# A change to a kernel

A Trainium2 kernel in Tile. Each change is traced through the code before it is run; then its result is given, and at the end why.

## The inputs

From the reference program:

~~~python
D_MODEL = 1024
BATCH = 1
SEQ = 1024
DEPTH = 1
GRID_W = 64
MEM_LEN = 256
ML_HEADS = 4
ML_WIDTH = D_MODEL // 2
ML_DIM = ML_WIDTH // ML_HEADS
ML_CHUNK = 128
NA_HEADS = 8
NA_WIDTH = D_MODEL - ML_WIDTH
NA_DIM = NA_WIDTH // NA_HEADS
NA_ROWS = 8
NA_COLS = 16
XA_HEADS = 4
XA_DIM = D_MODEL // XA_HEADS
D_FF = 128 * ((8 * D_MODEL // 3 + 127) // 128)
IN_COLS = 4 * ML_WIDTH + 4 * ML_HEADS + 3 * NA_WIDTH
DN_ALPHA = (2.0 * DEPTH) ** 0.25
DN_BETA = (8.0 * DEPTH) ** -0.25
LN_EPS = 1e-5
kernel_name = "hybrid_mlstm_natten_encoder"
_drawn_inputs = setup_inputs
def setup_inputs(seed: int = 0) -> dict:
    key = jax.random.key(seed)
    ks = jax.random.split(key, 28)
    L = DEPTH
    nrm = lambda k, shape: jax.random.normal(k, shape, jnp.float32)
    fb = jnp.linspace(3.0, 6.0, ML_HEADS, dtype=jnp.float32)
    f_fwd = 4 * ML_WIDTH + ML_HEADS
    f_bwd = 4 * ML_WIDTH + 3 * ML_HEADS
    b_in = 0.02 * nrm(ks[5], (L, IN_COLS))
    b_in = b_in.at[:, f_fwd:f_fwd + ML_HEADS].add(fb).at[:, f_bwd:f_bwd + ML_HEADS].add(fb)
    return {
        'x': nrm(ks[0], (BATCH, SEQ, D_MODEL)),
        'mem': nrm(ks[1], (BATCH, MEM_LEN, D_MODEL)),
        'ln_in_w': 1.0 + 0.02 * nrm(ks[2], (D_MODEL,)),
        'ln_in_b': 0.02 * nrm(ks[3], (D_MODEL,)),
        'w_in': nrm(ks[4], (L, D_MODEL, IN_COLS)) * D_MODEL ** -0.5,
        'b_in': b_in,
        'ml_norm_w': 1.0 + 0.02 * nrm(ks[6], (L, ML_WIDTH)),
        'na_rpb': 0.02 * nrm(ks[7], (L, NA_HEADS, 2 * NA_ROWS - 1, 2 * NA_COLS - 1)),
        'w_mix_out': nrm(ks[8], (L, D_MODEL, D_MODEL)) * (D_MODEL ** -0.5 * DN_BETA),
        'b_mix_out': 0.02 * nrm(ks[9], (L, D_MODEL)),
        'ln1_w': 1.0 + 0.02 * nrm(ks[10], (L, D_MODEL)),
        'ln1_b': 0.02 * nrm(ks[11], (L, D_MODEL)),
        'w_xq': nrm(ks[12], (L, D_MODEL, D_MODEL)) * D_MODEL ** -0.5,
        'w_xkv': nrm(ks[13], (L, D_MODEL, 2 * D_MODEL)) * D_MODEL ** -0.5,
        'w_xo': nrm(ks[14], (L, D_MODEL, D_MODEL)) * (D_MODEL ** -0.5 * DN_BETA),
        'b_xo': 0.02 * nrm(ks[15], (L, D_MODEL)),
        'ln2_w': 1.0 + 0.02 * nrm(ks[16], (L, D_MODEL)),
        'ln2_b': 0.02 * nrm(ks[17], (L, D_MODEL)),
        'w_up': nrm(ks[18], (L, D_MODEL, 2 * D_FF)) * D_MODEL ** -0.5,
        'b_up': 0.02 * nrm(ks[19], (L, 2 * D_FF)),
        'w_dw': nrm(ks[20], (L, 3, 2 * D_FF)) * 3.0 ** -0.5,
        'b_dw': 0.02 * nrm(ks[21], (L, 2 * D_FF)),
        'w_down': nrm(ks[22], (L, D_FF, D_MODEL)) * (D_FF ** -0.5 * DN_BETA),
        'b_down': 0.02 * nrm(ks[23], (L, D_MODEL)),
        'ln3_w': 1.0 + 0.02 * nrm(ks[24], (L, D_MODEL)),
        'ln3_b': 0.02 * nrm(ks[25], (L, D_MODEL)),
    }
def setup_inputs(seed=0):
    import zlib
    import numpy as np
    out = dict(_drawn_inputs(seed))
    spreads = {}
    factors = {'ml_norm_w': 21.518,
     'na_rpb': 171.859,
     'b_mix_out': 11.62,
     'ln1_w': 2.793,
     'ln1_b': 2.737,
     'b_xo': 3.286,
     'ln2_w': 2.724,
     'ln2_b': 2.698,
     'b_up': 6.462,
     'b_dw': 6.243,
     'b_down': 13.011,
     'ln3_w': 23.203,
     'ln3_b': 22.851}
    for name, (base, spread) in spreads.items():
        noise = np.random.default_rng([zlib.crc32(name.encode()), seed]).standard_normal(out[name].shape)
        drawn = base * np.exp(spread * noise) if base else spread * noise
        out[name] = jnp.asarray(drawn.astype(out[name].dtype))
    for name, factor in factors.items():
        out[name] = (out[name] * factor).astype(out[name].dtype)
    return out
~~~

## The kernel

This version passes the check below. Parts that the changes do not touch are left out, as marked.

~~~python
from contextlib import ExitStack, nullcontext
from functools import partial
import concourse.bass as bass
import concourse.tile as tile
from concourse import mybir
from concourse._compat import with_exitstack
F32 = mybir.dt.float32
F32R = mybir.dt.float32r
BF = mybir.dt.bfloat16
AF = mybir.ActivationFunctionType
OP = mybir.AluOpType
PSUM = bass.MemoryType.PSUM
D = 1024
SEQ = 1024
MEM = 256
NT = 8
FF = 2816
NFF = FF // 128
ALPHA = 2.0 ** 0.25
EPS = 1e-5
WP = 1088
BIG = 1e30
def mix(tc, anchor, main, total, fill, ftotal, lag, start=None):
    done = fdone = 0.0
    anchor[0] = start
    names = []
    more = True
    for cost in main:
        done += cost
        names.append(anchor[0])
        at = names[-1 - lag] if len(names) > lag else None
        while more and fdone / ftotal < done / total and at is not None:
            with tc.issue_after(at.ins):
                c = next(fill, None)
            if c is None:
                more = False
            else:
                fdone += c
    run(fill)
def run(gen):
    for _ in gen:
        pass
@with_exitstack
def encoder(ctx, tc, I, out, dbg=None):
    nc = tc.nc
    V, A, G, T, S = nc.vector, nc.scalar, nc.gpsimd, nc.tensor, nc.sync
    dbg = dbg or {}
    anchor = [None]
    def bcast_row(ap, n, off=0):
        return bass.AP(tensor=ap.tensor, offset=ap.offset + off, ap=[[0, 128], [1, n]])
    consts = ctx.enter_context(tc.tile_pool(name="consts", bufs=1, reuse_waits="tile"))
    vecs = ctx.enter_context(tc.tile_pool(name="vecs", bufs=1, reuse_waits="tile"))
    wp = ctx.enter_context(tc.tile_pool(name="weights", bufs=1, reuse_waits="tile"))
    xp = ctx.enter_context(tc.tile_pool(name="acts", bufs=1, reuse_waits="tile"))
    dram = ctx.enter_context(tc.tile_pool(name="scratch", bufs=1, space=bass.MemoryType.DRAM))
    pp = ctx.enter_context(tc.tile_pool(name="psum", bufs=1, space=PSUM))
    NB = {"X": 2, "Y": 3, "Z": 1, "tp": 2}
    SET = dict(tk="X", cl="X", xk="X", xv="X", st="X", stb="Y", rb="Y", s="Y", G="Z", num="Y", o="X", S="Y", xq="X", pv="X",
               fill="Z", fill2="ZX", out="XXYYYZ", z="XXYYYZ", dn=["tp"])
    turn = {}
    def bank(name):
        turn[name] = turn.get(name, -1) + 1
        tag = SET[name][turn[name] % len(SET[name])]
        return pp.tile([128, 512], F32, name=name, tag=tag, bufs=NB[tag])
    def tbank():
        return pp.tile([128, 512], F32, name="tp", tag="tp", bufs=2).rearrange("p (k t) -> p k t", k=4)
    def dscratch(name, shape):
        return dram.tile(shape, F32, name=name)
# ... lines 69 to 80 left out
    ident = consts.tile([128, 128], F32, name="ident")
    G.memset(ident, 0.0)
    G.affine_select(ident, ident, pattern=[[-1, 128]], compare_op=OP.not_equal, fill=1.0, base=0,
                    channel_multiplier=1)
    mhalf = consts.tile([128, 4], F32, name="mhalf")
    V.memset(mhalf, -0.5)
    bcol = consts.tile([128, 16], F32, name="bcol")
    S.dma_start(bcol, I["b_col"])
    def vec(i, name):
        t = vecs.tile([128, D], F32, name=f"vec{i}", tag=f"vec{i}")
        S.dma_start(t, bcast_row(I[name], D))
        return t
    def wload(src, a, b, eng=None, raw=None):
        n = a * b
        if raw is None:
            raw = wp.tile([128, WP], F32, name="wraw", tag="wraw", bufs=2)
        hi = wp.tile([128, WP], F32R, name="whi", tag="whi", bufs=5)
        lo = wp.tile([128, WP], F32R, name="wlo", tag="wlo", bufs=5)
        r3 = raw[:, :n]
        S.dma_start(r3, src)
        A.activation(hi[:, :n], r3, AF.Copy)
        (eng or G).tensor_tensor(lo[:, :n], r3, hi[:, :n].bitcast(F32), OP.subtract)
        return (hi[:, :n].rearrange("p (a b) -> p a b", a=a), lo[:, :n].rearrange("p (a b) -> p a b", a=a))
    class Stream:
        def __init__(self, items, ahead, eng=(None,)):
            self.items, self.ahead, self.eng, self.got, self.n = items, ahead, eng, {}, 0
        def get(self, i):
            while self.n < min(len(self.items), i + 1 + self.ahead):
                self.got[self.n] = wload(*self.items[self.n], self.eng[self.n % len(self.eng)])
                self.n += 1
            return self.got.pop(i)
    def slot(tag):
        return (xp.tile([128, 4096], F32R, name=tag + "h", tag=tag + "h"),
                xp.tile([128, 4096], F32R, name=tag + "l", tag=tag + "l"))
    def half_view(s):
        return tuple(t.rearrange("p (k t) -> p k t", k=8) for t in s)
    def mm3(ps, lh, ll, rh, rl, first, last):
        T.matmul(ps, lh, rh, start=first, stop=False)
        T.matmul(ps, lh, rl, start=False, stop=False)
        return T.matmul(ps, ll, rh, start=False, stop=last)
    def split(hi, lo, src, scale=None):
        if scale is None:
            A.activation(hi, src, AF.Copy)
            V.tensor_tensor(lo, src, hi.bitcast(F32), OP.subtract)
    def ln_tile(r, w_t, b_t, small, late=False, hold=None):
        st = small.tile([128, 2, 6], F32, name="lnst", bufs=3)
# ... lines 127 to 129 left out
        mv = small.tile([128, 2], F32, name="lnmv", bufs=3)
        V.bn_aggr(mv, st)
        rs = small.tile([128, 2], F32, name="lnrs", bufs=3)
# ... lines 133 to 143 left out
    def to_T(h, dst, tt):
        dh, dl = dst[tt // 4]
        o = (tt % 4) * 128
        for q in range(2):
            pt = tbank()
            for k in range(4):
                T.transpose(pt[:, k, :], h[:, (4 * q + k) * 128:(4 * q + k + 1) * 128], ident)
            split(dh[:, 4 * q:4 * q + 4, o:o + 128], dl[:, 4 * q:4 * q + 4, o:o + 128], pt)
    with ExitStack() as ca:
        yml = None
        with ExitStack() as cm:
            ml = cm.enter_context(tc.tile_pool(name="ml", bufs=1, reuse_waits="tile"))
            Vh = [ml.tile([128, 4, 4, 129], F32, name=f"V{i}") for i in range(2)]
            smallA = cm.enter_context(tc.tile_pool(name="smallA", bufs=1, reuse_waits="tile"))
            gates = ml.tile([128, NT, 16], F32, name="gates")
            for v_ in Vh:
                V.memset(v_[:, :, :, 128:129], 1.0)
            def Vc(c):
                return Vh[c // 4][:, c % 4]
            x1, x2 = slot("X1"), slot("X2")
            xT = [half_view(x1), half_view(x2)]
            def tok(k, tt):
                h, l = xT[tt // 4]
                o = (tt % 4) * 128
                return h[:, k, o:o + 128], l[:, k, o:o + 128]
            with ExitStack() as c1:
                w1 = c1.enter_context(tc.tile_pool(name="w1", bufs=1, reuse_waits="tile"))
                ones = smallA.tile([128, 128], F32, name="ones")
# ... lines 172 to 178 left out
                def tok_chunk(c, tt, w):
# ... lines 180 to 192 left out
                    else:
                        e = w1.tile([128, 256], F32, name="ev", tag="ev", bufs=3)
# ... lines 195 to 203 left out
                def load_x(tt):
                    xs[tt] = w1.tile([128, D], F32, name="x", tag="x", bufs=4)
                    S.dma_start(xs[tt], I["x"][tt * 128:(tt + 1) * 128, :])
# ... lines 207 to 210 left out
                btok = w1.tile([128, 1552], F32, name="btok")
                S.dma_start(btok, bcast_row(I["b_tok"], 1552))
                w1_ = [ws.get(2), ws.get(3)]
                mlw = w1.tile([128, 512], F32, name="mlw")
                for tt in range(NT):
                    if tt + 2 < NT:
                        load_x(tt + 2)
                    if tt == 4:
                        S.dma_start(mlw, bcast_row(I["ml_norm_w"], 512))
                    x = xs[tt]
                    ln_tile(x, lnw, lnb, smallA, late=tt < 3)
# ... lines 222 to 235 left out
            mw = cm.enter_context(tc.tile_pool(name="mw", bufs=1, reuse_waits="tile"))
            qk = [[mw.tile([128, 4, 512], F32, name=f"{n}{i}") for n in "qk"] for i in range(2)]
            def qc(c):
                o = (c % 4) * 128
                return qk[c // 4][0][:, :, o:o + 128]
            def kc(c):
                o = (c % 4) * 128
                return qk[c // 4][1][:, :, o:o + 128]
            triU = smallA.tile([128, 128], F32, name="triU", tag="triU")
            triL = smallA.tile([128, 128], F32, name="triL", tag="triL")
# ... lines 246 to 249 left out
            def s64(name):
                return smallA.tile([128, 64], F32, name=name)
            a_sb, g_sb, ekw, dec, dmin = (s64(n) for n in ("a_sb", "g_sb", "ekw", "dec", "dmin"))
            def gate_gen():
# ... lines 254 to 256 left out
                def dv(t, d):
                    return t[:, d * 32:(d + 1) * 32].rearrange("p (c h) -> p c h", c=8)
# ... lines 259 to 271 left out
                aend = smallA.tile([1, 64], F32, name="aend")
# ... lines 273 to 279 left out
                cx = [smallA.tile([64, 256], F32, name=f"cx{i}") for i in range(2)]
# ... lines 281 to 284 left out
                for s in (1, 2, 4, 8, 16, 32, 64):
                    a_, b_ = cx[cur], cx[1 - cur]
                    V.tensor_tensor(b_[0:32, 64:192], a_[0:32, 64:192], a_[0:32, 64 - s:192 - s], OP.max)
                    V.tensor_tensor(b_[32:64, 64:192], a_[32:64, 64:192], a_[32:64, 64 + s:192 + s], OP.max)
                    cur = 1 - cur
                cmx = cx[cur]
                gm = smallA.tile([64, 1], F32, name="gm")
# ... lines 292 to 296 left out
                rows = smallA.tile([1, 3, 64], F32, name="rows")
# ... lines 298 to 300 left out
                def jv(ap, j):
                    v = bass.AP(tensor=ap.tensor, offset=ap.offset + j * 4, ap=[ap.ap[0], [60 - 8 * j, 2], [1, 4]])
                    return v
# ... lines 304 to 312 left out
                mcol = smallA.tile([64, 1], F32, name="mcol")
                V.tensor_copy(mcol, pb[:64, 128:129])
                Mr = smallA.tile([128, 128], F32, name="Mr", tag="triU")[:64]
                V.tensor_scalar(Mr, cmx[:, 64:192], mcol, None, op0=OP.max)
                S.dma_start(mrow_d, Mr)
                ir = smallA.tile([128, 128], F32, name="ir", tag="triL")[:64]
# ... lines 319 to 331 left out
            def k_weighted(c, d):
                pt = tbank()
                for h in range(4):
                    T.transpose(pt[:, h, :], kc(c)[:, h, :], ident)
                kw = mw.tile([128, 4, 128], F32, name="kw", tag="kw", bufs=2)
                for h in range(4):
                    k = d * 32 + c * 4 + h
                    A.activation(kw[:, h, :], pt[:, h, :], AF.Copy, scale=ekw[:, k:k + 1])
                return kw
            def state(c, d, kw, prev, new, name):
                for hp in range(2):
                    ps = bank(name)[:, :258].rearrange("p (h e) -> p h e", h=2)
                    for i in range(2):
                        anchor[0] = T.matmul(ps[:, i, :], kw[:, 2 * hp + i, :], Vc(c)[:, 2 * hp + i, :], start=True,
                                             stop=True)
                    for i in range(2):
# ... lines 348 to 355 left out
            def Cb(c, h):
                b = 4 * c + h
                return cbt[b // 7][:, b % 7 * 129:b % 7 * 129 + 129]
            def back_gen():
                for i in range(3):
                    cbt.append(vecs.tile([128, D], F32, name=f"vec{i}", tag=f"vec{i}"))
                cbt.append(mw.tile([128, 903], F32, name="cb3"))
                for c in range(7, 0, -1):
                    kw = k_weighted(c, 1)
                    yield
                    state(c, 1, kw, partial(Cb, c) if c < 7 else None, partial(Cb, c - 1), "stb")
                    yield
            pre = {}
            def prep(c):
                cs = slice(c * 128, (c + 1) * 128)
                mo = mw.tile([128, 512], F32, name="mo", tag="mo", bufs=2)
                Ev, Qv = (wp.tile([128, WP], F32R, name=t_, tag=t_, bufs=5).bitcast(F32)[:, :1024].rearrange(
                    "p (d h t) -> p d h t", d=2, h=4) for t_ in ("whi", "wlo"))
                Es, Qs = [], []
                for d in range(2):
                    k0 = d * 32 + c * 4
                    E = Ev[:, d]
                    S.dma_start(E, bcast_row(mrow_d, 512, k0 * 128).rearrange("p (h t) -> p h t", h=4))
                    for h in range(4):
                        A.activation(E[:, h, :], E[:, h, :], AF.Exp, scale=-1.0,
# ... lines 381 to 386 left out
                    if (d == 0 and c > 0) or (d == 1 and c < 7):
                        q2 = Qv[:, d]
                        S.dma_start(q2, bcast_row(irow_d, 512, k0 * 128).rearrange("p (h t) -> p h t", h=4))
                        G.tensor_tensor(q2, q2, qc(c), OP.mult)
                    Qs.append(q2)
                S.dma_start(mo, mo_d[cs, :])
                pre[c] = mo, Es, Qs
            def gram(c):
                pg_ = bank("G").rearrange("p (h t) -> p h t", h=4)
                for h in range(4):
                    T.matmul(pg_[:, h, :], kc(c)[:, h, :], qc(c)[:, h, :], start=True, stop=True)
                for E in pre[c][1]:
                    V.tensor_tensor(E, E, pg_, OP.mult)
            colw = Stream([(I["w_col"][i], 8, 128) for i in range(16)], 2)
            bsc = smallA.tile([128, 16], F32, name="bsc")
            sml = 128.0 ** -0.5
            V.tensor_copy(bsc, bcol)
            V.tensor_scalar(bsc[:, 4:8], bcol[:, 4:8], sml, None, op0=OP.mult)
            V.tensor_scalar(bsc[:, 8:12], bcol[:, 8:12], -0.125, None, op0=OP.mult)
            gg = gate_gen()
            bg = back_gen()
            next(gg)
            wc = {}
            n = 0
            todo = [(i, hf) for i in range(14) for hf in range(2)] + [(14, 1), (15, 1), (14, 0), (15, 0)]
            for i, hf in todo:
                    if i not in wc:
                        wc[i] = colw.get(i)
                    wh, wl = wc[i]
                    next(gg, None)
                    if n >= 17:
                        next(bg, None)
                    if n == 30:
                        prep(0)
                        gram(0)
                    n += 1
                    ps = bank("cl")
                    for k in range(8):
                        mm3(ps, wh[:, k, :], wl[:, k, :], xT[hf][0][:, k, :], xT[hf][1][:, k, :], k == 0, k == 7)
                    b = bsc[:, i:i + 1]
                    ts = slice(hf * 512, hf * 512 + 512)
                    if i < 4:
                        V.tensor_scalar(qk[hf][0][:, i, :], ps, b, None, op0=OP.add)
                    elif i < 8:
                        V.tensor_scalar(qk[hf][1][:, i - 4, :], ps, sml, b, op0=OP.mult, op1=OP.add)
                    else:
                        e = mw.tile([128, 512], F32, name="ev2", tag="ev2", bufs=2)
                        if i < 12:
                            V.tensor_scalar(e, ps, -0.125, b, op0=OP.mult, op1=OP.add)
                        else:
                            V.tensor_scalar(e, ps, b, None, op0=OP.add)
                        S.dma_start(nqk_d[i - 8, :, ts], e)
            yml = tuple(t.rearrange("p (k t) -> p k t", k=4) for t in slot("X1"))
            x2b = slot("X2")
            oraw = [x2b[0].bitcast(F32)[:, i * D:(i + 1) * D] for i in range(4)]
            memT_h = x2b[1][:, 0:2048].rearrange("p (k t) -> p k t", k=8)
            memT_l = x2b[1][:, 2048:4096].rearrange("p (k t) -> p k t", k=8)
            def mem_gen():
                for q in range(2):
                    raw = wp.tile([128, WP], F32, name="wraw", tag="wraw", bufs=2)
                    S.dma_start(raw[:, :1024], I["memT"][:, q * 1024:(q + 1) * 1024])
                    A.activation(x2b[1][:, q * 1024:(q + 1) * 1024], raw[:, :1024], AF.Copy)
                    V.tensor_tensor(x2b[1][:, 2048 + q * 1024:2048 + (q + 1) * 1024], raw[:, :1024],
                                    x2b[1][:, q * 1024:(q + 1) * 1024].bitcast(F32), OP.subtract)
                items = [(I["w_xk"][i], 8, 128) for i in range(8)]
                items += [(I["w_xv"][c, kh], 4, 256) for c in range(4) for kh in range(2)]
                ws = Stream(items, 2, (V, None))
                yield 0
                for i in range(8):
                    wh, wl = ws.get(i)
                    ps = bank("xk")[:, :256]
                    for k in range(8):
                        mm3(ps, wh[:, k, :], wl[:, k, :], memT_h[:, k, :], memT_l[:, k, :], k == 0, k == 7)
                    e = mw.tile([128, 512], F32, name="ev2", tag="ev2", bufs=2)
                    A.activation(e[:, :256], ps, AF.Copy)
                    S.dma_start(xk_d[i], e[:, :256])
                    yield 1
                for c in range(4):
                    w = [ws.get(8 + 2 * c), ws.get(9 + 2 * c)]
                    for mt in range(2):
                        ps = bank("xv")[:, :256]
                        for k in range(8):
                            wh, wl = w[k // 4]
                            mm3(ps, memT_h[:, k, mt * 128:(mt + 1) * 128], memT_l[:, k, mt * 128:(mt + 1) * 128],
                                wh[:, k % 4, :], wl[:, k % 4, :], k == 0, k == 7)
                        e = mw.tile([128, 512], F32, name="ev2", tag="ev2", bufs=2)
                        A.activation(e[:, :256], ps, AF.Copy)
                        S.dma_start(xv_d[mt * 128:(mt + 1) * 128, c * 256:(c + 1) * 256], e[:, :256])
                        yield 1
            def ml_gen():
                Cf = None
                kw = k_weighted(0, 0)
                for c in range(NT):
                    cs = slice(c * 128, (c + 1) * 128)
                    mo, Es, Qs = pre.pop(c)
                    if c < 7:
                        prep(c + 1)
                    yield 0
                    hm = mw.tile([128, 4, 128], F32, name="hm", tag="hm", bufs=2)
                    for d in range(2):
                        k0 = d * 32 + c * 4
                        Cs = Cf if d == 0 else partial(Cb, c)
                        for hp in range(2):
                            ps = bank("num")[:, :258].rearrange("p (h e) -> p h e", h=2)
                            for i in range(2):
                                h = 2 * hp + i
                                T.matmul(ps[:, i, :], Es[d][:, h, :], Vc(c)[:, h, :], start=True, stop=Qs[d] is None)
                                if Qs[d] is not None:
                                    anchor[0] = T.matmul(ps[:, i, :], Qs[d][:, h, :], Cs(h), start=False,
                                                         stop=True)
                            dn = mw.tile([128, 2], F32, name="dn", bufs=4)
                            V.scalar_tensor_tensor(dn, ps[:, :, 128], -1.0, dmin[:, k0 + 2 * hp:k0 + 2 * hp + 2],
                                                   op0=OP.mult, op1=OP.max)
                            V.tensor_tensor(dn, ps[:, :, 128], dn, OP.max)
                            V.reciprocal(dn, dn)
                            for i in range(2):
                                h = 2 * hp + i
                                if d == 0:
                                    A.activation(hm[:, h, :], ps[:, i, :128], AF.Copy, scale=dn[:, i:i + 1])
                                else:
                                    V.scalar_tensor_tensor(hm[:, h, :], ps[:, i, :128], dn[:, i:i + 1], hm[:, h, :],
                                                           op0=OP.mult, op1=OP.add)
                        yield 1.8
                    if c < 7:
                        Ct = mw.tile([128, 4, 129], F32, name="Cf", tag="Cf", bufs=2)
                        Cn = partial(lambda t_, h: t_[:, h, :], Ct)
                        state(c, 0, kw, Cf, Cn, "st")
                        Cf = Cn
                        gram(c + 1)
                        kw = k_weighted(c + 1, 0) if c < 6 else None
                    yield 2.3
                    st = mw.tile([128, 4, 6], F32, name="hst", bufs=2)
                    mv = mw.tile([128, 4, 2], F32, name="hmv", bufs=2)
                    for h in range(4):
                        V.bn_stats(st[:, h, :], hm[:, h, :])
                    for h in range(4):
                        V.bn_aggr(mv[:, h, :], st[:, h, :])
                    rs = mw.tile([128, 4], F32, name="hrs", bufs=2)
                    V.tensor_scalar(rs, mv[:, :, 1], EPS, None, op0=OP.add)
                    G.tensor_tensor(rs, rs, mhalf, OP.pow)
                    nb = mw.tile([128, 4], F32, name="hnb", bufs=2)
                    V.scalar_tensor_tensor(nb, mv[:, :, 0], -1.0, rs, op0=OP.mult, op1=OP.mult)
                    for h in range(4):
                        A.activation(hm[:, h, :], hm[:, h, :], AF.Identity, scale=rs[:, h:h + 1], bias=nb[:, h:h + 1])
                    V.tensor_tensor(hm, hm, mo.rearrange("p (h t) -> p h t", h=4), OP.mult)
                    pt = tbank()
                    for h in range(4):
                        T.transpose(pt[:, h, :], hm[:, h, :], ident)
                    split(yml[0][:, :, cs], yml[1][:, :, cs], pt)
                    yield 0.5
            mg = mem_gen()
            next(mg)
            mix(tc, anchor, ml_gen(), 48.3, mg, 14.5, 0)
        def out_w(wname, k0, engs=(None,) * 4, raws=(None,) * 4):
            return [wload(I[wname][(k0 + k) * 128:(k0 + k + 1) * 128, :], 1, 1024, engs[k], raws[k])
                    for k in range(4)]
        def out_half(w, y, res, dst, work, name, after=None, bias=None, rbufs=3, early=False):
            rs = {}
            def load_r(tt):
                if tt == 0 and early:
                    rs[tt] = wp.tile([128, WP], F32, name="wraw", tag="wraw", bufs=2)[:, :D]
                else:
                    rs[tt] = work.tile([128, D], F32, name="r", tag="r", bufs=rbufs)
                S.dma_start(rs[tt], res[tt * 128:(tt + 1) * 128, :])
            load_r(0)
            yield 0
            for tt in range(NT):
                if tt + 1 < NT:
                    load_r(tt + 1)
                r = rs.pop(tt)
                for ch in range(2):
                    ps = bank(name)
                    for k in range(4):
                        yh, yl = y(k, tt)
                        wh, wl = w[k]
                        cc = slice(ch * 512, ch * 512 + 512)
                        mm3(ps, yh, yl, wh[:, 0, cc], wl[:, 0, cc], k == 0, k == 3)
                    rc = r[:, ch * 512:ch * 512 + 512]
                    if bias is not None:
                        V.scalar_tensor_tensor(rc, rc, ALPHA, ps, op0=OP.mult, op1=OP.add)
                    else:
                        V.tensor_tensor(rc, ps, rc, OP.add)
                    yield 1
                if bias is not None:
                    G.tensor_tensor(r, r, bias, OP.add)
                if dst is not None:
                    S.dma_start(dst[tt * 128:(tt + 1) * 128, :], r)
                if after is not None:
                    yield from after(tt, r)
        wA = out_w("w_mix_out", 0, (V, None, V, None), oraw)
        yna = tuple(t.rearrange("p (k t) -> p k t", k=4) for t in slot("X2"))
        with ExitStack() as cn:
            nw = cn.enter_context(tc.tile_pool(name="nw", bufs=1, reuse_waits="tile"))
            masks = vecs.tile([128, D], F32, name="vec0", tag="vec0").bitcast(BF)[:, :1920]
            G.dma_start(masks, I["na_mask"])
            mo_ = {}
            o = 0
            for ct in range(3):
                for R in (8, 12):
                    mo_[ct, R] = masks[:, o:o + R * 32].rearrange("p (r c) -> p r c", c=32)
                    o += R * 32
            tabs = {}
            def tab_tiles(ct):
                for rt, R in ((0, 8), (1, 12), (3, 8)):
                    tabs[ct, rt] = nw.tile([128, R, 32], F32, name=f"tb{ct}_{rt}")
            def q_tiles(i):
                return tuple(nw.tile([128, 4, 128], F32R, name=f"qs{n}{i}") for n in "hl")
            tab_tiles(0)
            qs = [q_tiles(0)]
            tab_tiles(1)
            wide1 = nw.tile([128, 12, 48], F32, name="wide")
            tab_tiles(2)
            qs += [q_tiles(1), q_tiles(2)]
            for n_, w_, b_ in (("qr", 1024, 2), ("kr", 1024, 2), ("kh", 512, 2), ("kl", 512, 2), ("r", 1024, 2)):
                nw.tile([128, w_], F32, name=n_, tag=n_, bufs=b_)
            for a_, b_ in qs:
                V.memset(a_.bitcast(F32), 0.0)
                V.memset(b_.bitcast(F32), 0.0)
            CB = [0, 8, 24, 32]
            def na_gen():
                n = 0
                for p in range(4):
                    if p % 2:
                        wide = wide1
                    else:
                        wide = vecs.tile([128, D], F32, name="vec1", tag="vec1")[:, :576].rearrange(
                            "p (r c) -> p r c", r=12)
                    S.dma_start(wide, I["na_wide"][p])
                    if p == 0:
                        qr = vecs.tile([128, D], F32, name="vec2", tag="vec2").rearrange("p (r c) -> p r c", c=64)
                        kr = wp.tile([128, WP], F32, name="wraw", tag="wraw", bufs=2)[:, :D].rearrange(
                            "p (r c) -> p r c", c=64)
                    else:
                        qr = nw.tile([128, 16, 64], F32, name="qr", tag="qr", bufs=2)
                        kr = nw.tile([128, 16, 64], F32, name="kr", tag="kr", bufs=2)
                    S.dma_start(qr, nqk_d[p].rearrange("p (r c) -> p r c", c=64))
                    S.dma_start(kr, nqk_d[4 + p].rearrange("p (r c) -> p r c", c=64))
                    for cb in range(4):
                        ct = (0, 1, 1, 2)[cb]
                        k0 = CB[cb]
                        if cb != 2:
                            for rt, R, dk0 in ((0, 8, 4), (1, 12, 0), (3, 8, 0)):
                                tb = tabs[ct, rt]
                                x0 = (16, 8, 0)[ct]
                                G.tensor_tensor(tb, mo_[ct, R], wide[:, dk0:dk0 + R, x0:x0 + 32], OP.subtract)
                        qh, ql = qs[n % 3]
                        n += 1
                        for h in range(2):
                            hs = slice(h * 64, h * 64 + 64)
                            src = qr[hs, :, cb * 16:cb * 16 + 16].rearrange("p (g r) c -> p g r c", r=4)
                            oh = qh[hs, :, h * 64:h * 64 + 64].rearrange("p g (r c) -> p g r c", c=16)
                            ol = ql[hs, :, h * 64:h * 64 + 64].rearrange("p g (r c) -> p g r c", c=16)
                            A.activation(oh, src, AF.Copy)
                            (V if n < 3 else G).tensor_tensor(ol, src, oh.bitcast(F32), OP.subtract)
                        kh = nw.tile([128, 16, 32], F32R, name="kh", tag="kh", bufs=2)
                        kl = nw.tile([128, 16, 32], F32R, name="kl", tag="kl", bufs=2)
                        A.activation(kh, kr[:, :, k0:k0 + 32], AF.Copy)
                        (V if n < 3 else G).tensor_tensor(kl, kr[:, :, k0:k0 + 32], kh.bitcast(F32), OP.subtract)
                        vt = nw.tile([128, 4, 128], F32, name="vt", tag="vt", bufs=3)
                        for g in range(4):
                            S.dma_start(vt[:, g, :],
                                        bass.AP(tensor=nv_d.tensor, offset=nv_d.offset + (g * 256 + k0) * 512 + p * 128,
                                                ap=[[64 * 512, 4], [512, 32], [1, 128]]))
                        po = bank("o").rearrange("p (g t) -> p g t", g=4)
                        for g in range(4):
                            r0, R, rt = ((0, 8, 0), (0, 12, 1), (4, 12, 1), (8, 8, 3))[g]
                            nk = R * 32
                            ps = bank("S")[:, :nk]
                            mm3(ps, qh[:, g, :], ql[:, g, :], kh[:, r0:r0 + R, :].rearrange("p r c -> p (r c)"),
                                kl[:, r0:r0 + R, :].rearrange("p r c -> p (r c)"), True, True)
                            P = nw.tile([128, 384], F32, name="P", tag="P", bufs=5)
                            mn = nw.tile([128, 2], F32, name="mn", bufs=6)
                            V.tensor_tensor_reduce(P[:, :nk], ps, tabs[ct, rt].rearrange("p r c -> p (r c)"), 1.0, BIG,
                                                   OP.add, OP.min, mn[:, 0:1])
                            A.activation(P[:, :nk], P[:, :nk], AF.Exp, scale=-1.0, bias=mn[:, 0:1],
                                         accum_out=mn[:, 1:2])
                            V.reciprocal(mn[:, 1:2], mn[:, 1:2])
                            V.tensor_scalar(P[:, :nk], P[:, :nk], mn[:, 1:2], None, op0=OP.mult)
                            yield 1
                            nb = R // 4
                            pt = tbank()
                            for b in range(nb):
                                T.transpose(pt[:, b, :], P[:, b * 128:(b + 1) * 128], ident)
                            PT = nw.tile([128, 3, 128], F32, name="PT", tag="PT", bufs=3)
                            A.activation(PT[:, :nb, :], pt[:, :nb, :], AF.Copy)
                            for b in range(nb):
                                anchor[0] = T.matmul(po[:, g, :], vt[:, r0 // 4 + b, :], PT[:, b, :], start=b == 0,
                                                     stop=b == nb - 1)
                            yield 1
                        for h in range(2):
                            hs = slice(h * 64, h * 64 + 64)
                            src = po[hs, :, h * 64:h * 64 + 64].rearrange("p g (r c) -> p g r c", c=16)
                            oh = yna[0][hs, p, :].rearrange("p (g r c) -> p g r c", r=4, c=64)[:, :, :, cb * 16:cb * 16 + 16]
                            ol = yna[1][hs, p, :].rearrange("p (g r c) -> p g r c", r=4, c=64)[:, :, :, cb * 16:cb * 16 + 16]
                            split(oh, ol, src)
            def ylk(y):
                return lambda k, tt: (y[0][:, k, tt * 128:(tt + 1) * 128], y[1][:, k, tt * 128:(tt + 1) * 128])
            wB = []
            bmo = nw.tile([128, D], F32, name="bmo")
            def out_a():
                yield from out_half(wA, ylk(yml), h0_d, part0_d, nw,
                                    "fill", bias=bmo, rbufs=2, early=True)
                wB.extend(out_w("w_mix_out", 4, (V, None, V, None)))
            oa = out_a()
            for _ in range(3):
                next(oa)
            S.dma_start(bmo, bcast_row(I["b_mix_out"], D))
            mix(tc, anchor, na_gen(), 128.0, oa, 14.0, 0)
    if "yml" in dbg:
        S.dma_start(dbg["yml"], yml[0].bitcast(F32))
        S.dma_start(dbg["yna"], yna[0].bitcast(F32))
        S.dma_start(dbg["ymll"], yml[1].bitcast(F32))
        S.dma_start(dbg["ynal"], yna[1].bitcast(F32))
    with ExitStack() as cb_:
        yp = cb_.enter_context(tc.tile_pool(name="yp", bufs=1, reuse_waits="tile"))
        small = cb_.enter_context(tc.tile_pool(name="smallB", bufs=1, reuse_waits="tile"))
        LAG = 3
        def slotY():
            return (yp.tile([128, 4096], F32R, name="Yh", tag="Yh"), yp.tile([128, 4096], F32R, name="Yl", tag="Yl"))
        with ExitStack() as cB:
            wk = cB.enter_context(tc.tile_pool(name="wkB", bufs=1, reuse_waits="tile"))
            h1 = [half_view(slot("X1")), half_view(slotY())]
            lw, lb = vec(0, "ln1_w"), vec(1, "ln1_b")
            rq = []
            holds = []
            def after1(tt, r):
                holds.append(ln_tile(r, lw, lb, small, hold=holds[-1] if holds else None))
                S.dma_start(h1_d[tt * 128:(tt + 1) * 128, :], r)
                rq.append((tt, r))
                if len(rq) > LAG:
                    t_, r_ = rq.pop(0)
                    to_T(r_, h1, t_)
                yield 1
            run(out_half(wB, ylk(yna), part0_d, None, wk, "out", after1, rbufs=7))
            if "h1" in dbg:
                for i in range(2):
                    S.dma_start(dbg["h1"][i], h1[i][0].bitcast(F32))
                    S.dma_start(dbg["h1l"][i], h1[i][1].bitcast(F32))
            qsl = [half_view(slot("X2")), None]
            xqw = Stream([(I["w_xq"][i % 8], 8, 128) for i in range(16)], 2)
            def xq_gen():
                for n in range(16):
                    hf, i = n // 8, n % 8
                    if n == 8:
                        qsl[1] = half_view(slot("X1"))
                    wh, wl = xqw.get(n)
                    ps = bank("xq" if n < XQ0 else "fill2")
                    for k in range(8):
                        a = mm3(ps, wh[:, k, :], wl[:, k, :], h1[hf][0][:, k, :], h1[hf][1][:, k, :], k == 0, k == 7)
                    if n < XQ0:
                        anchor[0] = a
                    qh, ql = qsl[hf][0][:, i, :], qsl[hf][1][:, i, :]
                    A.activation(qh, ps, AF.Copy, scale=-1.0 / 16.0)
                    V.scalar_tensor_tensor(ql, ps, -1.0 / 16.0, qh.bitcast(F32), op0=OP.mult, op1=OP.subtract)
                    yield 1
            XQ0 = 4
            xg = xq_gen()
            for i in range(XQ0):
                if i > 0:
                    t_, r_ = rq.pop(0)
                    to_T(r_, h1, t_)
                next(xg)
        with ExitStack() as cC:
            wk = cC.enter_context(tc.tile_pool(name="wkC", bufs=1, reuse_waits="tile"))
            kvs = {}
            def load_kv(h):
                raw = wk.tile([128, 1024], F32, name="kvr", tag="kvr")
                kr, vr = (raw[:, i * 512:i * 512 + 512].rearrange("p (a m) -> p a m", a=2) for i in range(2))
                t = [wk.tile([128, 2, 256], F32R, name=n, tag=n, bufs=2) for n in ("kh", "kl", "vh", "vl")]
                S.dma_start(kr, xk_d[2 * h:2 * h + 2].rearrange("a p m -> p a m"))
                S.dma_start(vr, xv_d[:, h * 256:(h + 1) * 256].rearrange("(a p) m -> p a m", p=128))
                for s, a, b in ((kr, t[0], t[1]), (vr, t[2], t[3])):
                    A.activation(a, s, AF.Copy)
                    G.tensor_tensor(b, s, a.bitcast(F32), OP.subtract)
                kvs[h] = t
            def attn(order):
                for h, hf in order:
                    kh, kl, vh, vl = kvs[h]
                    qh, ql = qsl[hf]
                    PTh = wk.tile([128, 2, 512], F32R, name="PTh", tag="PTh", bufs=2)
                    PTl = wk.tile([128, 2, 512], F32R, name="PTl", tag="PTl", bufs=2)
                    for tt in range(4):
                        t0 = slice(tt * 128, tt * 128 + 128)
                        ps = bank("S")[:, :256]
                        for kk in range(2):
                            mm3(ps, qh[:, 2 * h + kk, t0], ql[:, 2 * h + kk, t0], kh[:, kk, :], kl[:, kk, :],
                                kk == 0, kk == 1)
                        mn = small.tile([128, 2], F32, name="mn", bufs=6)
                        V.tensor_reduce(mn[:, 0:1], ps, axis=mybir.AxisListType.X, op=OP.min)
                        P = wk.tile([128, 256], F32, name="P", tag="P", bufs=3)
                        A.activation(P, ps, AF.Exp, scale=-1.0, bias=mn[:, 0:1], accum_out=mn[:, 1:2])
                        V.reciprocal(mn[:, 1:2], mn[:, 1:2])
                        V.tensor_scalar(P, P, mn[:, 1:2], None, op0=OP.mult)
                        pt = tbank()
                        for b in range(2):
                            T.transpose(pt[:, b, :], P[:, b * 128:(b + 1) * 128], ident)
                        split(PTh[:, :, t0], PTl[:, :, t0], pt[:, 0:2, :])
                        yield 1
                    for dd in range(2):
                        ps = bank("pv")
                        for b in range(2):
                            ds_ = slice(dd * 128, dd * 128 + 128)
                            anchor[0] = mm3(ps, vh[:, b, ds_], vl[:, b, ds_], PTh[:, b, :], PTl[:, b, :], b == 0, b == 1)
                        split(qh[:, 2 * h + dd, :], ql[:, 2 * h + dd, :], ps)
                        yield 1
                    if hf == 1 and h < 2:
                        load_kv(h + 2)
            def okT(k0):
                def f(k, tt):
                    o = (tt % 4) * 128
                    return tuple(t[:, k0 + k, o:o + 128] for t in qsl[tt // 4])
                return f
            load_kv(0)
            load_kv(1)
            mix(tc, anchor, attn([(0, 0), (1, 0)]), 12.0, xg, 14.0, 0, anchor[0])
            wD = []
            def out_c():
                yield from out_half(out_w("w_xo", 0, (V, None, V, None)), okT(0), h1_d, part1_d, wk, "fill2",
                                    bias=vec(2, "b_xo"), rbufs=2)
                wD.extend(out_w("w_xo", 4, (V, None, V, None)))
            mix(tc, anchor, attn([(0, 1), (1, 1), (2, 0), (3, 0), (2, 1), (3, 1)]), 36.0, out_c(), 15.0, 0)
        def ztile():
            return [bank("z"), bank("z")]
        groups = [[2 * i, 2 * i + 1] for i in range(9)] + [[18, 19, 20, 21]]
        items, where = [], {}
        def want(key, it):
            where[key] = len(items)
            items.append(it)
        seq = [("up", 0), ("up", 1)]
        for gi in range(9):
            seq += [("up", 2 * gi + 2), ("up", 2 * gi + 3), ("down", gi)]
        seq += [("up", 20), ("up", 21), ("down", 9)]
        for kind, v in seq:
            if kind == "up":
                want(("g", v), (I["w_up"][v], 8, 128))
                want(("u", v), (I["w_up"][NFF + v], 8, 128))
            else:
                for f in groups[v]:
                    want(("d", f), (I["w_down"][f * 128:(f + 1) * 128, :], 1, 1024))
        ws = Stream(items, 1)
        def zmm(w, z, hf):
            wh, wl = w
            for k in range(8):
                mm3(z[hf], wh[:, k, :], wl[:, k, :], h2[hf][0][:, k, :],
                    h2[hf][1][:, k, :], k == 0, k == 7)
        with ExitStack() as cD:
            wk = cD.enter_context(tc.tile_pool(name="wkD", bufs=1, reuse_waits="tile"))
            h2 = [half_view(slotY()), None]
# ... lines 835 to 837 left out
            def after2(tt, r):
                if tt == 4:
                    h2[1] = half_view(slot("X2"))
                holds.append(ln_tile(r, lw, lb, small, hold=holds[-1] if holds else None, late=tt == NT - 1))
                S.dma_start(h2_d[tt * 128:(tt + 1) * 128, :], r)
                rq.append((tt, r))
                if len(rq) > LAG:
                    t_, r_ = rq.pop(0)
                    to_T(r_, h2, t_)
                yield 1
# ... lines 848 to 863 left out
        with ExitStack() as cE:
            wk = cE.enter_context(tc.tile_pool(name="wkE", bufs=1, reuse_waits="tile"))
            yr = tuple(t.rearrange("p (f t) -> p f t", f=4) for t in slot("X1"))
            acc = wk.tile([128, NT, D], F32, name="acc")
            for tt in range(NT):
                S.dma_start(acc[:, tt, :], h2_d[tt * 128:(tt + 1) * 128, :])
            bup = wk.tile([128, 2 * NFF], F32, name="bup")
            wdw = wk.tile([128, 3, 2 * NFF], F32, name="wdw")
            bef = wk.tile([128, 2 * NFF], F32, name="bef")
# ... lines 873 to 875 left out
            e0 = wk.tile([128, 2, 2 * NFF], F32, name="e0")
# ... lines 877 to 897 left out
            for kind, v in seq:
                if kind == "up":
# ... lines 900 to 908 left out
                    cg = wk.tile([128, SEQ], F32, name="cg", tag="cg", bufs=2)
                    if v % 2:
                        cu = vecs.tile([128, SEQ], F32, name="vec1", tag="vec1")
                    else:
                        cu = wk.tile([128, SEQ], F32, name="cu", tag="cu")
# ... lines 914 to 925 left out
                    def part(ps, i, tt, ch):
                        t0 = slice(tt * 128, tt * 128 + 128)
                        c0 = slice(ch * 512, ch * 512 + 512)
                        wh, wl = wd[i]
                        f = fs[i] % 4
                        mm3(ps, yr[0][:, f, t0], yr[1][:, f, t0], wh[:, 0, c0], wl[:, 0, c0], i == 0, i == len(fs) - 1)
                    def add(ps, tt, ch):
                        c0 = slice(ch * 512, ch * 512 + 512)
                        if v == 0:
                            V.scalar_tensor_tensor(acc[:, tt, c0], acc[:, tt, c0], ALPHA, ps, op0=OP.mult, op1=OP.add)
                        else:
                            V.tensor_tensor(acc[:, tt, c0], ps, acc[:, tt, c0], OP.add)
# ... lines 938 to 959 left out
_OUT = ((1, SEQ, D), "float32")
def layout(inputs):
    import numpy as np
    f = lambda n: np.asarray(inputs[n], dtype=np.float32)
    C = np.ascontiguousarray
# ... lines 965 to 967 left out
    for n in ("ln_in_w", "ln_in_b"):
        a[n] = C(f(n))
    for n in ("ml_norm_w", "b_mix_out", "ln1_w", "ln1_b", "b_xo", "ln2_w", "ln2_b", "b_down", "ln3_w", "ln3_b"):
        a[n] = C(f(n)[0])
    for n in ("w_mix_out", "w_xo", "w_down"):
        a[n] = C(f(n)[0])
    w, b = f("w_in")[0], f("b_in")[0]
    def kpieces(m):
        return m.reshape(2, 4, 128, m.shape[1]).transpose(0, 2, 1, 3)
    def cols(m):
        return C(m.reshape(8, 128, m.shape[1] // 128, 128).transpose(2, 1, 0, 3))
# ... lines 979 to 1015 left out
def kernel(**inputs):
    import concourse.bacc as bacc
    from concourse.bass_utils import run_bass_kernel_spmd
    arrays = layout(inputs)
    nc = bacc.Bacc("TRN2", target_bir_lowering=False, num_devices=1)
    aps = {n: nc.dram_tensor(f"in_{n}_dram", a.shape, F32, kind="ExternalInput").ap() for n, a in arrays.items()}
    out = nc.dram_tensor("out_0_dram", (SEQ, D), F32, kind="ExternalOutput").ap()
    with tile.TileContext(nc, schedule_with_timeline_sim=True) as tc:
        encoder(tc, aps, out)
    r = run_bass_kernel_spmd(nc, [{f"in_{n}_dram": a for n, a in arrays.items()}], core_ids=[0])
    return r.results[0]["out_0_dram"].reshape(_OUT[0])
~~~

## The check

Each version is built for the chip and then run in the instruction-level simulator with its race detector on. The run must end, and the outputs must be finite and agree with the reference within bounds. A version can fail by a data race, a semaphore race, a deadlock, NaN or inf, wrong values, a read of memory that it has not written, or a refusal by the build. The simulator fills memory that was never written with NaN and refuses most reads of bytes that still belong to an earlier tile. Tile gives a tile its slot at its first write; tiles of one tag take their slots in the order in which the code first writes them, while other ready work may be reordered; a deadlock over slots is found when the kernel is built.

## Change 1, to the kernel above

~~~diff
--- before.py
+++ after.py
@@ -536,7 +536,7 @@
                     yield 0.5
             mg = mem_gen()
             next(mg)
-            mix(tc, anchor, ml_gen(), 48.3, mg, 14.5, 0)
+            mix(tc, anchor, ml_gen(), 48.3, mg, 14.5, 3)
         def out_w(wname, k0, engs=(None,) * 4, raws=(None,) * 4):
             return [wload(I[wname][(k0 + k) * 128:(k0 + k + 1) * 128, :], 1, 1024, engs[k], raws[k])
                     for k in range(4)]
@@ -573,7 +573,7 @@
                     S.dma_start(dst[tt * 128:(tt + 1) * 128, :], r)
                 if after is not None:
                     yield from after(tt, r)
-        wA = out_w("w_mix_out", 0, (V, None, V, None), oraw)
+        wA = out_w("w_mix_out", 0, (None, V, None, V), oraw)
         yna = tuple(t.rearrange("p (k t) -> p k t", k=4) for t in slot("X2"))
         with ExitStack() as cn:
             nw = cn.enter_context(tc.tile_pool(name="nw", bufs=1, reuse_waits="tile"))
@@ -599,9 +599,9 @@
             qs += [q_tiles(1), q_tiles(2)]
             for n_, w_, b_ in (("qr", 1024, 2), ("kr", 1024, 2), ("kh", 512, 2), ("kl", 512, 2), ("r", 1024, 2)):
                 nw.tile([128, w_], F32, name=n_, tag=n_, bufs=b_)
-            for a_, b_ in qs:
-                V.memset(a_.bitcast(F32), 0.0)
-                V.memset(b_.bitcast(F32), 0.0)
+            for (a_, b_), e_ in zip(qs, (V, G, G)):
+                e_.memset(a_.bitcast(F32), 0.0)
+                e_.memset(b_.bitcast(F32), 0.0)
             CB = [0, 8, 24, 32]
             def na_gen():
                 n = 0
@@ -688,10 +688,10 @@
                                     "fill", bias=bmo, rbufs=2, early=True)
                 wB.extend(out_w("w_mix_out", 4, (V, None, V, None)))
             oa = out_a()
-            for _ in range(3):
+            for _ in range(5):
                 next(oa)
             S.dma_start(bmo, bcast_row(I["b_mix_out"], D))
-            mix(tc, anchor, na_gen(), 128.0, oa, 14.0, 0)
+            mix(tc, anchor, na_gen(), 128.0, oa, 15.0, 1)
     if "yml" in dbg:
         S.dma_start(dbg["yml"], yml[0].bitcast(F32))
         S.dma_start(dbg["yna"], yna[0].bitcast(F32))
~~~

### Trace

1. The diff, in order.
 a. `mix(tc, anchor, ml_gen(), 48.3, mg, 14.5, 3)`: lag 0 becomes 3. Touches the NoSync anchors of `mem_gen`, banks `X`, tags `whi`, `wlo`, `wraw`, `ev2`.
 b. `wA`: engines of the `lo` subtraction swap. Touches `whi`/`wlo` tiles and the `oraw` views of `X2h`.
 c. Memsets of `qs`: pair 0 stays on V, pairs 1 and 2 go to G.
 d. `for _ in range(5): next(oa)`: two more steps of `out_a` are traced before the DMA that fills `bmo`. Touches `bmo`, `r`, `wraw`, bank `Z`, `part0_d`.
 e. The `na_gen` mix: ftotal 15.0, lag 1.

2. Hunk a, arithmetic. `at = names[-1 - lag] if len(names) > lag else None` and `while more and fdone / ftotal < done / total and at is not None`. `start` is None. For c=0: yield 0 gives names[0]=None. Direction d=0 has `Qs[0] is None`, as c>0 fails, so no anchor is set and names[1]=None. Direction d=1 sets `anchor[0]`, so names[2] is a matmul. The yield of 2.3 gives names[3], after `state` has set another. The fourth entry looks at names[0]=None and the fifth at names[1]=None. The sixth looks at names[2], and the fill begins there. At that point done is 1.8+1.8+2.3+0.5+0=6.4, a ratio of 0.133, so two units of fill are traced (1/14.5=0.069, 2/14.5=0.138). A middle trip adds about two units per chunk. The final `run(fill)` takes any remainder.

3. Does the older anchor make a cycle? `issue_after` adds an edge from each fill instruction to an instruction already traced, and names[-4] is older than names[-1]. Such edges point backwards only and likely bind less than before. An older anchor is still an instruction already traced, so by itself it closes no cycle.

4. Is there a slot deadlock on `whi`, bufs=5? `prep(c+1)` takes one, while `pre[c]` holds one. In the xv part, `ws.get(9 + 2 * c)` with ahead 2 leaves up to four stream tiles live. A sixth tile waits for one to be released. The releasing readers are either the num matmuls of chunk c, which need Ev(c) and not Ev(c+1), or xv matmuls, which need stream tiles already written. Neither reader set needs the tile being waited for. The lines of `prep` that are left out belong to the exp and the mask. Nothing printed closes a cycle, though the exact schedule cannot be formed by hand; a small doubt remains.

5. Hunk b. `(eng or G).tensor_tensor(lo[:, :n], r3, hi[:, :n].bitcast(F32), OP.subtract)`: with `(None, V, None, V)` pieces 0 and 2 run on G, and 1 and 3 on V. All operands are SBUF tiles over 128 partitions starting at partition 0, so both engines may take them and the quadrant condition does not arise. `oraw` is read before `slot("X2")` makes the new `yna` tiles, and those are first written in `na_gen`'s `split`, so Tile's release covers the readers on either engine. Closed.

6. Hunk c. Three pairs zip with `(V, G, G)`, and every pair gets both memsets. The tiles are SBUF, and G cannot reach only PSUM. The next writer of qs[1] is `A.activation(oh, src, AF.Copy)` on a part of the tile; this is a WAW on a tracked tile, so Tile places the semaphore. Off-diagonal zeros remain. Closed.

7. Hunk d: which steps of `out_half` run in five `next` calls?
 - next 1: `load_r(0)` into `wraw` (early), then `yield 0`.
 - next 2: tt=0, `load_r(1)`, ch=0, four `mm3`, `V.scalar_tensor_tensor(rc, rc, ALPHA, ps, ...)`, `yield 1`.
 - next 3: ch=1, the same, `yield 1`. The earlier code stopped here.
 - next 4: leaves the ch loop and runs `G.tensor_tensor(r, r, bias, OP.add)` with bias=`bmo`, then the store to `part0_d[0:128]`. Then tt=1: `load_r(2)`, ch=0, `yield 1`.
 - next 5: tt=1, ch=1, `yield 1`.

8. Who has written `bmo` by next 4? `bmo = nw.tile([128, D], F32, name="bmo")` only makes the tile. Its sole writer is `S.dma_start(bmo, bcast_row(I["b_mix_out"], D))`, which stands after the loop of five. In the text the G read of tile row block 0 therefore precedes the only write.

9. Could Tile move the DMA before the add? Its dependencies come from tracing order: the read is recorded first, so the later DMA becomes a WAR behind it. Reordering cannot put the write first. Could another writer stand in, such as a placeholder tile? The placeholder loop names `qr`, `kr`, `kh`, `kl` and `r`, never `bmo`, and writes nothing. A tile gets its slot at its first write, so at the read `bmo` has no content and possibly no address at all. The suspicion is confirmed: 1024 columns on 128 partitions are read without ever being written.

10. Where would the value go? If the read were let through, NaN fill would enter `r`, then `part0_d` rows 0 to 127, then the `V.tensor_tensor(rc, ps, rc, OP.add)` of the second half and `ln1`. Row blocks tt=1 to 7 are safe: for tt=1 the bias add runs in next 6, after the DMA.

11. The rest of hunk d. `r` has bufs=2: `load_r(1)` and `load_r(2)` take both. `load_r(3)` comes in the step that follows tt=1 and waits for tt=1's store, which is traced earlier in that same step. The `wraw` used for tt=0 has its last readers before `kr` at p=0 asks for one. Bank `Z`, with one buffer, serves four `fill` tiles in turn, each evacuated by V. Closed.

12. Hunk e. `out_half` has 17 yields in all. Five are spent, so 12 remain against ftotal 15.0; the thirteenth call extends `wB` and returns None, or `run(fill)` does this. The count is short of 15, but it only paces. Lag 1 with `start` None skips the first yield or two of `na_gen`. `wB` is complete before `out_half(wB, ...)`. Closed.

13. Weighing. The `bmo` read in step 8 holds on every schedule, because tracing order fixes it. The slot order of step 4 is only a remote possibility. The forecast is a read of never-written memory at the bias add of tt=0, whether the builder or the simulator reports it; NaN would be the consequence rather than the first fault.

Verdict before the run: it reads memory that it has not written, or goes out of bounds (chance of passing: 3 in 100).

### Result

The version read memory that it had not written, or went out of bounds.

~~~text
RuntimeError: Attempt to read data for sbuf tensor bmo_4523 (id: 426) accessed memory that's potentially conflicting with
  - cb3_2392 (line 362, id: 181)
  - ev2_2977 (line 433, id: 220)
  - ev2_3005 (line 433, id: 221)
  - ev2_4436 (line 472, id: 394)
~~~

## Trying a fix

Step 8 found it: `bmo_4523` (id 426) is read before any write. Its bytes still belong to earlier `mw` tiles: `cb3_2392` from line 362, `ev2_2977` and `ev2_3005` from 433, `ev2_4436` from 472. The write must precede the fourth `next(oa)`.

~~~diff
--- before.py
+++ after.py
@@ -689,7 +689,9 @@
                 wB.extend(out_w("w_mix_out", 4, (V, None, V, None)))
             oa = out_a()
-            for _ in range(5):
+            for _ in range(3):
                 next(oa)
             S.dma_start(bmo, bcast_row(I["b_mix_out"], D))
+            for _ in range(2):
+                next(oa)
             mix(tc, anchor, na_gen(), 128.0, oa, 15.0, 1)
     if "yml" in dbg:
~~~

All five steps stay ahead of `na_gen`, while the `bmo` DMA now precedes the first bias add, so that add waits for data and the earlier `mw` tiles are released first. No tile or byte is added. The remaining risk is a slot cycle from lag 3: two `whi` tiles of `prep` and four stream tiles compete for five slots, though the readers that free one need no sixth tile. A pass is likely. Chance of passing: 88 in 100.

The patched version passed the check.

The run bears out that tracing the write of `bmo` before the fourth `next(oa)` removes the fault, and shows that lag 3 builds and runs without a deadlock beside the other hunks. The patch gives up no part of the change: five steps still precede `na_gen`. Neither the engine swaps nor the lags were tested alone, and the patched version was not run on a chip.

## Why change 1 failed

A dependency follows traced order: a write traced after a read waits behind it and cannot supply it. The failing and patched versions differ only in where the `bmo` DMA stands among the five calls, and they bear this out. Before the change, `range(3)` stopped the generator ahead of the first bias add. A chip would be harmed too, by the code's order: leftover bytes would serve as the bias of the first 128 rows and go on to `part0_d` (not run).

The trace in hindsight. Steps 7 and 8 decided it, by counting the five calls and finding the single writer behind them. Step 10 is false where it says "NaN fill would enter `r`": the message puts the read on bytes that conflict with `cb3` and `ev2`, so leftover values are likely there; step 13 repeats it with "NaN would be the consequence". Step 3 is too wide where it says "adds an edge from each fill instruction": the edge goes only from the fill's instructions on the engine of the anchor, which is TensorE here. Step 4 rested partly on left-out lines of `prep` and stayed open; the patched version keeps that lag, so it builds and runs in the simulator without a deadlock. The engine swaps, the memsets and the lag 1 of the second mix pass there too, all together. None of this settles the chip.

To carry over. When a change advances a generator by more steps before a write, list every statement the extra steps trace, up to the next yield, and check that the write on which each of their reads relies is already traced.
